# A change to a kernel

A Trainium2 kernel in raw Bass. Each change is traced through the code before it is run; then its result is given, and at the end why.

## The inputs

From the reference program:

~~~python
D_MODEL = 2048
BATCH = 1
SEQ = 256
DEPTH = 2
N_MIXERS = 2
FOX_HEADS = 16
FOX_HEAD_DIM = D_MODEL // FOX_HEADS
RET_HEADS = 8
RET_QK_DIM = D_MODEL // RET_HEADS
RET_V_DIM = 2 * RET_QK_DIM
D_FF = 4 * D_MODEL
Q_BLOCK = 128
RET_CHUNK = 128
RMS_EPS = 1e-6
ROPE_BASE = 10000.0
N_FOX = (DEPTH + 1) // 2
N_RET = DEPTH // 2
kernel_name = "fox_retnet_hybrid_trunk"
_drawn_inputs = setup_inputs
def setup_inputs(seed: int = 0) -> dict:
    key = jax.random.key(seed)
    ks = jax.random.split(key, 24)
    D = D_MODEL
    def w(k, shape, fan_in):
        return jax.random.normal(k, shape, jnp.float32) * (fan_in ** -0.5)
    def gain(k, shape):
        return 1.0 + 0.05 * jax.random.normal(k, shape, jnp.float32)
    fd = FOX_HEADS * FOX_HEAD_DIM
    rk = RET_HEADS * RET_QK_DIM
    rv = RET_HEADS * RET_V_DIM
    return {
        "x": jax.random.normal(ks[0], (BATCH, SEQ, D), jnp.float32),
        "fox_norm": gain(ks[1], (N_FOX, D)),
        "fox_wq": w(ks[2], (N_FOX, D, fd), D),
        "fox_wk": w(ks[3], (N_FOX, D, fd), D),
        "fox_wv": w(ks[4], (N_FOX, D, fd), D),
        "fox_wf": w(ks[5], (N_FOX, D, FOX_HEADS), D),
        "fox_bf": jax.random.uniform(ks[6], (N_FOX, FOX_HEADS), jnp.float32, 1.0, 5.0),
        "fox_wo": w(ks[7], (N_FOX, fd, D), fd),
        "ret_norm": gain(ks[8], (N_RET, D)),
        "ret_wq": w(ks[9], (N_RET, D, rk), D),
        "ret_wk": w(ks[10], (N_RET, D, rk), D),
        "ret_wv": w(ks[11], (N_RET, D, rv), D),
        "ret_wg": w(ks[12], (N_RET, D, rv), D),
        "ret_gn": gain(ks[13], (N_RET, rv)),
        "ret_wo": w(ks[14], (N_RET, rv, D), rv),
        "mlp_norm": gain(ks[15], (DEPTH, D)),
        "mlp_up": w(ks[16], (DEPTH, D, D_FF), D),
        "mlp_down": w(ks[17], (DEPTH, D_FF, D), D_FF),
        "final_norm": gain(ks[18], (D,)),
    }
def setup_inputs(seed=0):
    import zlib
    import numpy as np
    out = dict(_drawn_inputs(seed))
    spreads = {}
    factors = {'ret_gn': 3.155}
    for name, (base, spread) in spreads.items():
        noise = np.random.default_rng([zlib.crc32(name.encode()), seed]).standard_normal(out[name].shape)
        drawn = base * np.exp(spread * noise) if base else spread * noise
        out[name] = __import__('jax').numpy.asarray(drawn.astype(out[name].dtype))
    for name, factor in factors.items():
        out[name] = (out[name] * factor).astype(out[name].dtype)
    return out
~~~

## The kernel

This version passes the check below. Parts that the changes do not touch are left out, as marked.

~~~python
from collections import namedtuple
from contextlib import ExitStack
import concourse.bass as bass
from concourse import mybir
from concourse.alu_op_type import AluOpType as ALU
F32 = mybir.dt.float32
F32R = mybir.dt.float32r
ACT = mybir.ActivationFunctionType
AX_X = mybir.AxisListType.X
P = 128
D = 2048
S = 256
TOKS = S // P
NB = 512
KT = D // P
PER_SLOT = 2
SLOTS = KT // PER_SLOT
SW = PER_SLOT * NB
RAW = 4
QUADS = D // NB
# ... lines 21 to 23 left out
RET_HEADS, RET_QK, RET_V = 8, 256, 512
RET_HALF = RET_HEADS // 2
D_FF = 8192
SUPER = D_FF // D
# ... lines 28 to 30 left out
MLP_BLOCKS = SUPER * 2 * QUADS
# ... lines 32 to 34 left out
PAIRS = MLP_BLOCKS // 2
# ... lines 36 to 39 left out
SEVEN = 7
KT_SEVEN = 4
REST = SLOTS - KT_SEVEN // PER_SLOT
B11, TAU1, TAU3, B21, TAU2, B22, TAU4 = range(SEVEN)
S1, S2, S3, S4 = range(4)
PLAIN_PAIR, SEVEN_PAIR, ONE_BLOCK = range(3)
TILES_OF = (2 * SLOTS, SEVEN + 2 * REST, SLOTS)
# ... lines 47 to 50 left out
def list_units():
    units, at = [], dict(block=FOX_BLOCKS, tiles=0, loads=0, pairs=0, sevens=0, ones=0)
    def add(kind, sums=0, first_bank="acc"):
        units.append(Unit(kind, sums=sums, first_bank=first_bank, **at))
# ... lines 55 to 64 left out
    for half in range(2):
# ... lines 66 to 68 left out
        for _ in range(QUADS // 2):
            add(SEVEN_PAIR, sums + 2 + half)
    mlp(SUPER + 4, SEVEN_PAIR)
    return units
UNITS = list_units()
MLP_TILES = UNITS[PAIRS].tiles
X_SUMS_OF_RET, A_SUMS_OF_RET, X_SUMS_OF_MLP = SUPER + 2, SUPER + 3, SUPER + 5
def mlp_unit(m, i):
    return m * (PAIRS + RET_UNITS) + i
def head_unit(hd):
# ... lines 79 to 86 stand in the diff
        return t
    return {B11: 0, TAU1: 0, TAU3: 1, B21: 3, TAU2: 0, B22: 2, TAU4: 0}.get(t, t - SEVEN + 4)
def last_tile_of_load(u, n):
    if UNITS[u].kind != SEVEN_PAIR:
        return n
    return (TAU4, TAU3, B22, B22)[n] if n < 4 else n - 4 + SEVEN
# ... lines 93 to 99 stand in the diff
    return ALL_TILES[n] if n >= 0 else None
def count_used():
    counts, n = {}, 0
    for u, t in ALL_TILES:
        if t not in (last_tile(u, 0), last_tile(u, 1)):
# ... lines 105 to 108 left out
def place_loads():
    places, filled, holds = {}, [0] * RAW_MLP, [None] * RAW_MLP
    ring = list(range(RAW_MLP))
    for u, unit in enumerate(UNITS):
# ... lines 113 to 116 left out
        for n in range(LOADS_OF[unit.kind]):
            r = ring[0]
            ring = ring[1:] + [r]
            if unit.kind == SEVEN_PAIR and n == 3:
                ring = ring[:-4] + ring[-3:] + ring[-4:-3]
            places[u, n] = r, filled[r], holds[r]
            filled[r] += 1
            holds[r] = u, n
    return places
PLACES = place_loads()
# ... lines 127 to 147 stand in the diff
C_ID, C_TRI, C_ONE, C_MASK = 0, P, 2 * P, 3 * P
C_COS = C_MASK + 3 * P
C_SIN = C_COS + TOKS * P
C_PICK = C_SIN + TOKS * P
C_END = C_PICK + HPG
XT_PIECES = ((0, 2), (2, 4), (4, 8), (8, 12), (12, 16))
# ... lines 154 to 163 left out
    def up(self, name, by=1):
        self.off[name] += by
    def loop(self, eng, n, body, **per_round):
        before, start = dict(self.base), dict(self.off)
# ... lines 168 to 176 left out
def build_trunk(nc, x, x_t, w_stream, gains, gn, wf, bf, consts, decay, out):
    with ExitStack() as ctx:
# ... lines 179 to 191 left out
        stage_both, evac_both = sb("stage", TOKS * NB), sb("evac", TOKS * NB)
        stage, evac = ([part[:, t * NB:(t + 1) * NB] for t in range(TOKS)] for part in (stage_both, evac_both))
# ... lines 194 to 203 left out
        ones = const[:, C_ONE:C_ONE + P]
# ... lines 205 to 258 left out
        def in_toks_and_tiles(part, quad):
            quads = part[:, :].rearrange("p (t d) -> p t d", t=TOKS)[:, :, quad * NB:(quad + 1) * NB]
# ... lines 261 to 264 left out
        acc = [bank(f"acc{t}") for t in range(TOKS)]
        tr_both = ctx.enter_context(nc.psum_tensor("tr", [P, TOKS * NB], F32))
        tr = [tr_both[:, t * NB:(t + 1) * NB] for t in range(TOKS)]
# ... lines 268 to 277 left out
        staged = pair("staged")
# ... lines 279 to 286 left out
        gain_in = sem("gain_in")
# ... lines 288 to 308 left out
        qk_done, qk_out = pair("qk_done"), pair("qk_out")
# ... lines 310 to 322 left out
        x_done, z_done, e_done, w_done = (sem(f"{n}_done") for n in ("x_bank", "z_bank", "e_bank", "w_bank"))
        x_out, z_out, e_out, w_out = (sem(f"{n}_out") for n in ("x_bank", "z_bank", "e_bank", "w_bank"))
# ... lines 325 to 328 left out
        turned, parked, fetched = sem("turned"), sem("parked"), sem("fetched")
# ... lines 330 to 342 left out
        def wait_used(eng, u, t):
            unit = UNITS[u]
            if unit.kind == ONE_BLOCK and t == last_tile(u, 1):
                eng.wait_ge(qk_done[1], unit.ones + 1)
            elif t == last_tile(u, 0):
                eng.wait_ge(z_done, unit.pairs + 1)
            elif t == last_tile(u, 1):
                eng.wait_ge(w_done, unit.pairs + 1)
            else:
                eng.wait_ge(mlp_used, USED[u, t])
        def wait_sum(eng, u, tau):
            eng.wait_ge(sum_made, 4 * UNITS[u].sevens + (TAU1, TAU3, TAU2, TAU4).index(tau) + 1)
        @block.sync
        def _(sp):
# ... lines 357 to 360 left out
            def load_xT(piece):
                first, end = XT_PIECES[piece]
# ... lines 363 to 396 left out
            def load_units():
                for u, unit in enumerate(UNITS):
                    for load in range(LOADS_OF[unit.kind]):
# ... lines 400 to 407 left out
                        sp.dma_start(mlp_raw(u, load), w_stream[unit.block + b, s]).then_inc(mlp_raw_in[r], 16)
# ... lines 409 to 418 left out
        def _(pool):
# ... lines 420 to 432 left out
            def turn(n):
                pool.wait_ge(turned, n + 1)
                pool.dma_start(park[n], stage_both[:, :]).then_inc(parked, 16)
                pool.wait_ge(parked, 16 * (n + 1))
# ... lines 437 to 462 left out
        def _(pe):
            T = Tally("block", "tr0", "tr1", "staged0", "staged1", "group", "ret_head")
            def product(lhs, tok, first, last, fresh=False):
                hi_t, lo_t = lhs
                for s in range(first, last):
                    if s == 0:
                        wait(pe, acc_out[tok], T("block"))
                        if fresh:
                            pe.wait_ge(tr_out[tok], T(f"tr{tok}"))
# ... lines 472 to 485 left out
            def batch(tok, by_act=False, blocks_ago=0):
                if by_act:
                    pe.wait_ge(acc_out[tok], T("block", 1 - blocks_ago))
                else:
                    T.up(f"staged{tok}")
                    pe.wait_ge(staged[tok], T(f"staged{tok}"))
                wait(pe, tr_out[tok], T(f"tr{tok}"))
# ... lines 493 to 506 left out
            xT, aT = (xT_hi, xT_lo), (aT_hi, aT_lo)
# ... lines 508 to 562 left out
            def scores(j):
                b = sc[j % 2]
                if j == 0:
                    pe.wait_ge(cum_out, T("group") + 1)
                    for t in range(TOKS):
                        pe.wait_ge(tr_out[t], T(f"tr{t}"))
# ... lines 569 to 583 left out
            def mix_values(tok, blocks_ago):
                pe.wait_ge(acc_out[tok], T("block", 1 - blocks_ago))
                pe.wait_ge(pT_out, T("group") * HPG)
                wait(pe, tr_out[tok], T(f"tr{tok}"))
# ... lines 588 to 678 left out
            def both_tokens(u, t, lhs, kt, half, start=(False, False)):
                banks = banks_of(u)[2 * half:2 * half + 2]
                dones = qk_done if UNITS[u].kind == ONE_BLOCK else ((x_done, z_done), (e_done, w_done))[half]
                last = t == last_tile(u, half)
                wait_made(u, t)
                for kk in range(PER_SLOT):
                    for tok in range(TOKS):
                        ins = products(banks[tok], *x_part(lhs, tok, kt + kk), mlp_slot(u, t), kk,
                                       start[tok] and kk == 0, last and kk == 1)
                        if last and kk == 1:
                            ins.then_inc(dones[tok], 1)
                if not last:
                    ins.then_inc(mlp_used, 1)
            def wait_turned():
                for t in range(TOKS):
                    pe.wait_ge(tr_out[t], T(f"tr{t}"))
            def skip_staged(count):
                for t in range(TOKS):
                    T.up(f"staged{t}", count)
            def plain_pair(u):
                for t in range(TOKS):
                    pe.wait_ge(acc_out[t], T("block"))
                for t in range(2 * SLOTS):
                    half, s = t // SLOTS, t % SLOTS
                    if half == 0 and s == SLOTS - 2:
                        wait_turned()
# ... lines 705 to 711 stand in the diff
                    pe.wait_ge(turn_out, first_turn + 1)
                pe.wait_ge(e_out if after_block else x_out, unit.pairs)
                block_sum(u, B11, x, lambda kk: x_part(lhs, 0, kk), True, True)
                pe.wait_ge(s_lo, unit.sums)
                wait(pe, v_made, unit.sevens)
                wait(pe, o_out, TOKS * heads_done)
                block_sum(u, TAU1, mix[1], lambda kk: s_part(up, S1, kk), True, True)
                pe.wait_ge(w_out if after_block else z_out, unit.pairs)
                block_sum(u, TAU3, z, lambda kk: s_part(up, S3, kk), True, True)
                pe.wait_ge(t1_out, unit.sevens + 1)
                block_sum(u, B21, x, lambda kk: x_part(lhs, 0, 2 + kk), False, False)
                between(B21)
                wait(pe, u_made, unit.sevens)
                block_sum(u, TAU2, mix[0], lambda kk: s_part(up, S2, kk), True, True)
                between(TAU2)
                if after_block:
                    pe.wait_ge(qk_out[0], unit.ones)
                else:
                    pe.wait_ge(e_out, unit.pairs)
                block_sum(u, B22, e, lambda kk: s_part(up, S4, kk), True, False)
                between(B22)
# ... lines 733 to 755 stand in the diff
                        t = SEVEN + REST + s
                        if tok == 0:
                            wait_made(u, t)
                        for kk in range(PER_SLOT):
                            ins = products(sc[tok], *x_part(aT, tok, KT_SEVEN + s * PER_SLOT + kk), mlp_slot(u, t), kk,
                                           tok == 1 and s == 0 and kk == 0, s == REST - 1 and kk == 1)
# ... lines 762 to 777 stand in the diff
            skip_staged(OF_FOUR)
            def ret_scores(hd):
                for t in range(TOKS):
                    pe.wait_ge(tr_out[t], T(f"tr{t}"))
                q = [qkT[:, dd * S:(dd + 1) * S] for dd in range(2)]
                k = [qkT[:, (2 + dd) * S:(3 + dd) * S] for dd in range(2)]
                for dd in range(2):
                    pe.matmul(tr[0][:, 0:S], k[dd][:, 0:P], q[dd], start=(dd == 0), stop=(dd == 1))
                for dd in range(2):
                    m = pe.matmul(tr[0][:, S:S + P], k[dd][:, P:S], q[dd][:, P:S], start=(dd == 0), stop=(dd == 1))
                m.then_inc(score_done, 1)
            def ret_mix(hd):
                pe.wait_ge(inner_made, hd + 1)
                pe.wait_ge(v_made, UNITS[head_unit(hd) + 1].sevens + 1)
                pe.wait_ge(x_out, UNITS[head_unit(hd) + 1].pairs + 1)
# ... lines 793 to 801 left out
            def query_key_block(hd):
                u = head_unit(hd)
                pe.wait_ge(x_out, UNITS[u].pairs)
                pe.wait_ge(z_out, UNITS[u].pairs)
                for s in range(SLOTS):
                    if hd == 0 and s == SLOTS - 2:
                        wait_turned()
                    elif hd == 0 and s % 2 == 0:
                        pe.wait_ge(turn_out, RET_NORM_AT + 1 + s // 2)
# ... lines 811 to 815 left out
            def value_gate_pair(hd):
                def between(t):
                    if t == TAU2:
                        own()
                    if t == TAU4:
                        pending()
                    if t == SEVEN + 2:
                        ret_scores(hd)
                    if t == SEVEN + REST + 2:
                        ret_mix(hd)
                seven_pair(head_unit(hd) + 1, xT, between, after_block=True, heads_done=hd)
            def wo_pair(half, n):
                def between(t):
                    if n == 0 and t == SEVEN:
                        own()
                    if n == 0 and t == SEVEN + 1:
                        pending()
# ... lines 833 to 842 left out
        def _(act):
# ... lines 844 to 857 left out
            def batch_hi(tok, dst, quad):
                T.up(f"tr{tok}")
                act.wait_ge(tr_done[tok], T(f"tr{tok}"))
                act.activation(dst[:, bass.ds(quad * NB + tok * D, NB)], tr[tok][:, :],
                               ACT.Copy).then_inc(tr_hi[tok], 1)
            def batch_qk(tok, dst):
                act.wait_ge(tr_done[tok], T(f"tr{tok}", 1))
                act.activation(dst.rearrange("p (j s) -> p j s", j=4)[:, :, tok * P:(tok + 1) * P],
                               tr[tok][:, :].rearrange("p (j s) -> p j s", j=4), ACT.Copy).then_inc(tr_out[tok], 1)
                T.up(f"tr{tok}")
            def acc_to(tok, dst, func, scale):
                act.wait_ge(acc_done[tok], T("block", 1))
                act.activation(dst, acc[tok][:, :], func, scale=scale).then_inc(acc_out[tok], 1)
# ... lines 871 to 875 left out
            def roots():
                T.up("norm")
                act.wait_ge(mean_made, T("norm"))
# ... lines 879 to 961 left out
            for t in range(TOKS):
                act.wait_ge(acc_done[t], 1)
                act.activation(stage[t][:, :], mix[t][:, :], ACT.Copy, scale=factor(t, rstd)).then_inc(acc_out[t], 1)
# ... lines 965 to 1004 left out
            def adds_before_mlp():
                add_block(0, normed=True, batches=True)
                act.activation(mlp_parts[0], tr[1][:, :], ACT.Copy).then_inc(full_out, 1)
                T.loop(act, QUADS - 2, lambda n: add_block(n + 1, normed=True, batches=True),
                       block=1, tr0=1, tr1=1, squared=2)
            def hi(u, t):
                before = tile_at(u, t, RING)
                slot = mlp_slot(u, t)
                if before:
                    wait_used(act, *before)
                elif slot == SLOTS - 1:
                    act.wait_ge(acc_done[1], T("block", 1))
                else:
                    act.wait_ge(w_used, T("block") * (SLOTS - 1) + (slot + 1))
                if UNITS[u].kind == SEVEN_PAIR and t in (TAU1, TAU3, TAU2, TAU4):
                    wait_sum(act, u, t)
                else:
                    wait_landed(act, u, load_of(u, t))
                act.activation(w_hi[:, slot * SW:(slot + 1) * SW], mlp_raw(u, load_of(u, t)),
                               ACT.Copy).then_inc(mlp_hi, 1)
            def s_high(count, up, sums=mlp_sums):
                act.wait_ge(s_made, count)
                act.activation(w_hi[:, s_cols(up)], sums, ACT.Copy).then_inc(s_hi, 1)
            def copy_full(u, parts=mlp_parts):
                wait(act, u_made, UNITS[u].sevens)
                act.activation(parts[0], tr[1][:, :], ACT.Copy).then_inc(full_out, 1)
# ... lines 1031 to 1037 left out
                act.activation(parts[3], banks_of(u)[1][:, :], ACT.Copy).then_inc(p7_out, 1)
            def squared_relu(tok, done, bank, out, count, n=0):
                act.wait_ge(done, count)
                wait(act, turned, n)
                act.wait_ge(tr_out[tok], T(f"tr{tok}"))
# ... lines 1043 to 1054 stand in the diff
            def turn_hi(n, dst, quad):
                act.wait_ge(fetched, GRID * 16 * (n + 1))
                act.activation(in_toks_and_tiles(dst, quad), fetched_tiles, ACT.Copy).then_inc(turn_hi_made, 1)
            def first_pair():
                u, n = mlp_unit(0, 0), QUADS - 1
# ... lines 1060 to 1062 left out
                s_high(1, True)
# ... lines 1064 to 1082 left out
            def high_v0(hd):
                u = head_unit(hd) + 1
                act.wait_ge(x_done, UNITS[u].pairs + 1)
                high_v(hd, 0, banks_of(u)[0][:, :])
            def high_v1(hd):
                act.wait_ge(z_out, UNITS[head_unit(hd) + 1].pairs + 1)
                high_v(hd, 1, ret_parts[1])
            def squares_of_o(hd):
                act.wait_ge(mixed, hd + 1)
                for t in range(TOKS):
                    act.activation(gate_r[t], mix[t][:, :], ACT.Square, accum_out=gsum[:, t:t + 1]).then_inc(gsq, 1)
# ... lines 1094 to 1100 left out
            def silu(hd, tok):
                act.wait_ge((e_out, w_out)[tok], UNITS[head_unit(hd) + 1].pairs + 1)
                act.activation(gate_r[tok], ret_parts[2 + tok], ACT.Silu,
                               scale=factor(tok, rstd)).then_inc(silu_made[tok], 1)
            def seven_pair(u, now, was, quad, p_quad, hd=None, sums_made=0, new_sums=0, turn=None, own_turn=0):
                unit = UNITS[u]
# ... lines 1107 to 1121 stand in the diff
                hi(u, TAU1)
                hi(u, TAU3)
# ... lines 1124 to 1142 stand in the diff
                if was_head:
                    silu(hd, 0)
                    silu(hd, 1)
                copy_p7(u)
# ... lines 1147 to 1153 stand in the diff
                if was_normed:
# ... lines 1155 to 1185 stand in the diff
                       else "up" if (i - 1) % 4 < 2 else "down")
                new_sums = (0, X_SUMS_OF_MLP - 1)[m] + 1 + (i - 1) // 4 + 1 if (i - 1) % 4 == 0 else 0
# ... lines 1188 to 1194 stand in the diff
                if hd == 0:
                    square_of_h(0, QUADS - 2, x_out, done)
                    hi(u, 0)
                    square_of_h(1, QUADS - 2, z_out, done)
                    for t in range(1, 6):
                        hi(u, t)
                    square_of_h(0, QUADS - 1, e_out, done)
                    hi(u, 6)
                    square_of_h(1, QUADS - 1, w_out, done)
# ... lines 1204 to 1223 left out
            def value_gate_pair(hd):
                u = head_unit(hd) + 1
                turned, quad = (xT_hi, QUADS - 1) if hd == 0 else (aT_hi, hd % RET_HALF - 1)
                new_sums = hd % RET_HALF == 1
# ... lines 1228 to 1246 left out
                for t in range(TOKS):
                    act.wait_ge(qk_done[t], hd + 1)
                    act.activation(evac[t][:, :], banks_of(u - 1)[t][:, :], ACT.Copy,
                                   scale=factor(t, rstd)).then_inc(qk_out[t], 1)
# ... lines 1251 to 1265 left out
            def wo_pair(half, n):
# ... lines 1267 to 1271 left out
                else:
                    seven_pair(u, "wo", "normed", 2, 0, sums_made=A_SUMS_OF_RET + 1, new_sums=X_SUMS_OF_MLP,
                               turn=MLP_NORM_AT)
# ... lines 1275 to 1290 left out
            act.wait_ge(mean_made, T("norm", 1))
# ... lines 1292 to 1304 left out
        def _(dve):
# ... lines 1306 to 1316 left out
            def batch_lo(tok, dst_hi, dst_lo, quad):
                T.up(f"hi{tok}")
                dve.wait_ge(tr_hi[tok], T(f"hi{tok}"))
                c = bass.ds(quad * NB + tok * D, NB)
                dve.tensor_tensor(dst_lo[:, c], tr[tok][:, :], dst_hi[:, c].bitcast(F32),
                                  ALU.subtract).then_inc(tr_out[tok], 1)
            def gained(tok, quad, dst=stage):
                dve.tensor_tensor(dst[tok][:, :], h[:, bass.ds(quad * NB + tok * D, NB)],
                                  gain[:, bass.ds(quad * NB, NB)], ALU.mult).then_inc(staged[tok], 1)
            def mean_squares():
                T.up("norm")
                dve.wait_ge(squared, T("norm") * TOKS * QUADS)
                step(dve.tensor_reduce(mean_sq, sumsq.rearrange("p (t n) -> p t n", t=TOKS), AX_X, ALU.add))
                dve.tensor_scalar(mean_eps, mean_sq, 1.0 / D, EPS, ALU.mult, ALU.add).then_inc(mean_made, 1)
                dve.wait_ge(mean_made, T("norm"))
# ... lines 1332 to 1346 left out
            dve.memset(stage[0][:, 0:S], 0.0).then_inc(warm_set, 1)
# ... lines 1348 to 1455 left out
            def add(tok, n):
                dve.wait_ge(acc_done[tok], T("block", 1))
                h_cols = h[:, bass.ds(n * NB + tok * D, NB)]
                dve.tensor_tensor(h_cols, acc[tok][:, :], h_cols, ALU.add).then_inc(acc_out[tok], 1)
# ... lines 1460 to 1488 left out
            def s_low(count, up, sums=mlp_sums):
                dve.wait_ge(s_hi, count)
                c = s_cols(up)
                dve.tensor_tensor(w_lo[:, c], sums, w_hi[:, c].bitcast(F32), ALU.subtract).then_inc(s_lo, 1)
            def adds_before_mlp():
                dve.wait_ge(gain_in, T("norm") * 16)
# ... lines 1495 to 1542 left out
            def add_bank(tok, quad, bank, done, out, count, scaled=True):
                dve.wait_ge(done, count)
                dve.wait_ge(folded, T("folded"))
                if scaled:
                    ins = dve.scalar_tensor_tensor(h_quad(tok, quad), bank[:, :], inv_ms[:, tok:tok + 1],
                                                   h_quad(tok, quad), ALU.mult, ALU.add)
                else:
                    ins = dve.tensor_tensor(h_quad(tok, quad), bank[:, :], h_quad(tok, quad), ALU.add)
                ins.then_inc(out, 1)
            def gained_after(tok, quad, out, count, dst=tr):
                dve.wait_ge(out, count)
                gained(tok, quad, dst)
            def turn_blocks(n):
                for t in range(TOKS):
                    dve.wait_ge(staged[t], STAGED[n])
                wait(dve, parked, 16 * n)
                dve.transpose(stage_both[:, :].rearrange("p (b m r) -> p m b r", b=GRID, r=TB),
                              tr_both[:, :].rearrange("p (m b c) -> p m b c", b=GRID, c=TB)).then_inc(turned, 1)
            def turn_lo(n, dst_hi, dst_lo, quad):
                dve.wait_ge(turn_hi_made, n + 1)
                dve.tensor_tensor(in_toks_and_tiles(dst_lo, quad), fetched_tiles,
                                  in_toks_and_tiles(dst_hi, quad).bitcast(F32), ALU.subtract).then_inc(turn_out, 1)
            def turned_sums(n):
                s = [mlp_sums[:, k * 2 * P:(k + 1) * 2 * P].rearrange("p (j a r) -> p j a r", j=2, a=GRID)
                     for k in range(4)]
                (a11, a12), (a21, a22) = ([fetched_tiles[:, t, j:j + 2] for j in (0, 2)] for t in range(TOKS))
                dve.wait_ge(fetched, GRID * 16 * (n + 1))
                step(dve.tensor_tensor(s[S1], a21, a22, ALU.subtract))
                step(dve.tensor_tensor(s[S2], a11, s[S1], ALU.subtract))
                dve.tensor_tensor(s[S3], a11, a21, ALU.subtract)
                dve.tensor_tensor(s[S4], a12, s[S2], ALU.subtract).then_inc(s_made, 1)
            def sum_to(dst, bank, part, done, out, count):
                dve.wait_ge(done, count)
                dve.tensor_tensor(dst, bank[:, :], part, ALU.add).then_inc(out, 1)
            def low_v(hd, tok, src):
                dve.wait_ge(v_hi_made[tok], hd + 1)
                dve.scalar_tensor_tensor(v_lo[tok], src, rstd[:, tok:tok + 1], v_hi[tok].bitcast(F32),
                                         ALU.mult, ALU.subtract).then_inc((x_out, v_low_made)[tok], 1)
# ... lines 1581 to 1596 left out
            def gated_out(hd, tok):
                dve.wait_ge(gated[tok], hd + 1)
                dve.wait_ge(o_out, TOKS * (hd + 1))
                dve.tensor_tensor(stage[tok][:, :], evac[tok][:, :], gate_r[tok], ALU.mult).then_inc(staged[tok], 1)
            def u_part(u, parts):
                wait_used(dve, u, TAU2)
# ... lines 1603 to 1624 left out
            def seven_pair(u, now, was, quad, p_quad, hd=None, normed=False, new_sums=0, end=False, turn=None,
                           own_turn=0):
                unit = UNITS[u]
                dst = (xT_hi, xT_lo) if was == "normed" else (aT_hi, aT_lo)
                q, done = unit.sevens, unit.pairs
                _, u_sum, v_sum, g_sum = mlp_parts
                up = now == "up"
# ... lines 1632 to 1655 stand in the diff
                tau4(u)
                if was_head:
                    inverse_of_o(hd)
                if was_up:
                    dve.wait_ge(turned, turn + 1)
                    sum_to(tr[0], sc[0], v_sum, e_done, e_out, done)
                if was_residual:
                    add_bank(0, p_quad + 1, sc[0], e_done, e_out, done, was_scaled)
                if was_head:
                    gate_sum(hd, 0)
                lo(u, B22)
                if was_up:
                    sum_to(tr[1], sc[1], g_sum, w_done, w_out, done)
                if was_residual:
# ... lines 1670 to 1676 stand in the diff
                lo(u, TAU4)
                if was_normed and not end:
                    gained_after(1, p_quad + 1, w_out, done, stage if by_pe else tr)
                if turn is not None and not by_pe:
                    turn_blocks(turn + 1)
                lo(u, 7)
                if was_head:
                    gated_out(hd, 0)
                lo(u, 8)
# ... lines 1686 to 1710 stand in the diff
                if was_head:
# ... lines 1712 to 1717 stand in the diff
                lo(u, 14)
# ... lines 1719 to 1737 stand in the diff
                was = ("plain up" if m == 0 and i == 1 else "normed" if i in (0, PAIRS - 1)
                       else "up" if (i - 1) % 4 < 2 else "down")
                new_sums = (0, X_SUMS_OF_MLP - 1)[m] + 1 + (i - 1) // 4 + 1 if (i - 1) % 4 == 0 else 0
                if m == 0 and i == PAIRS - 1:
# ... lines 1742 to 1748 stand in the diff
                e = evac[tok][:, :].rearrange("p (m f d) -> p m f d", m=2, f=2)
                o = stage[tok][:, :].rearrange("p (m f d) -> p m f d", m=2, f=2)
                r = [rot[:, k * S:(k + 1) * S].rearrange("p (m d) -> p m d", m=2) for k in range(4)]
                cos, sin = (const[:, c + tok * P:c + (tok + 1) * P].unsqueeze(1).broadcast_to([P, 2, P])
                            for c in (C_COS, C_SIN))
# ... lines 1754 to 1758 left out
                dve.tensor_tensor(o[:, :, 1, :], r[2], r[3], ALU.add).then_inc(staged[tok], 1)
# ... lines 1760 to 1765 left out
            def query_key_block(hd):
                u = head_unit(hd)
                done = UNITS[u].pairs
                if hd == 0:
# ... lines 1770 to 1778 left out
                    dve.wait_ge(parked, 16 * (RET_NORM_AT + 3))
# ... lines 1780 to 1807 left out
            def value_gate_pair(hd):
                u = head_unit(hd) + 1
                turned, quad = ((xT_hi, xT_lo), QUADS - 1) if hd == 0 else ((aT_hi, aT_lo), hd % RET_HALF - 1)
                new_sums = hd % RET_HALF == 1
                turns = hd != RET_HALF and not new_sums
# ... lines 1813 to 1835 left out
                dve.wait_ge(staged[0], staged_by_mlp + 2 * hd + 1)
# ... lines 1837 to 1878 left out
            dve.wait_ge(gain_in, 16 * 4)
            dve.wait_ge(mlp_lo, len(ALL_TILES))
            for t in range(TOKS):
                dve.wait_ge((x_out, z_out)[t], done)
                for n in range(QUADS - 1):
                    final_gain(t, n)
            dve.wait_ge(squared, T("norm") * TOKS * QUADS + TOKS * (QUADS - 1))
# ... lines 1886 to 1888 left out
            for t in range(TOKS):
                col = slice(t, t + 1)
                add_bank(t, QUADS - 1, sc[t], (e_done, w_done)[t], (e_out, w_out)[t], done)
                dve.wait_ge((e_out, w_out)[t], done)
# ... lines 1893 to 1899 left out
def weight_stream(fox_wk, fox_wq, fox_wv, fox_wo, ret_wq, ret_wk, ret_wv, ret_wg, ret_wo, mlp_up, mlp_down):
    import numpy as np
    stream = np.empty((BLOCKS, SLOTS, P, PER_SLOT, NB), np.float32)
    count = 0
# ... lines 1904 to 1923 left out
    for half in range(2):
# ... lines 1925 to 1935 left out
def shape_constants():
# ... lines 1937 to 1945 left out
    half = RET_QK // 2
# ... lines 1947 to 1991 left out
~~~

## The check

Each version is built for the chip and then run in the instruction-level simulator with its race detector on. The run must end, and the outputs must be finite and agree with the reference within bounds. A version can fail by a data race, a semaphore race, a deadlock, NaN or inf, wrong values, a read of memory that it has not written, or a refusal by the build. The simulator fills memory that was never written with NaN and refuses most reads of bytes that still belong to an earlier tile.

## Change 1, to the kernel above

~~~diff
--- before.py
+++ after.py
@@ -79,8 +79,19 @@
     return PAIRS + hd // RET_HALF * HALF_UNITS + hd % RET_HALF * 2
 def wo_unit(half, n):
     return PAIRS + half * HALF_UNITS + 2 * RET_HALF + n
+LATE = {mlp_unit(m, i) for m in range(2) for i in range(2, PAIRS, 4)}
+LATE_REST = 2
+def rest_of(u, r):
+    if u not in LATE:
+        return r // REST, r % REST
+    early = REST - LATE_REST
+    if r < 2 * early:
+        return r // early, r % early
+    return (r - 2 * early) // LATE_REST, early + (r - 2 * early) % LATE_REST
 def last_tile(u, half):
     kind = UNITS[u].kind
+    if u in LATE and not half:
+        return TILES_OF[kind] - 1 - LATE_REST
     return TILES_OF[kind] - 1 - (0 if half or kind == ONE_BLOCK else (REST if kind == SEVEN_PAIR else SLOTS))
 def load_of(u, t):
     if UNITS[u].kind != SEVEN_PAIR:
@@ -93,7 +104,10 @@
 def block_and_slot(u, n):
     if UNITS[u].kind != SEVEN_PAIR:
         return n // SLOTS, n % SLOTS
-    return ((0, 0), (1, 0), (1, 1), (0, 1))[n] if n < 4 else ((n - 4) // REST, (n - 4) % REST + 2)
+    if n < 4:
+        return ((0, 0), (1, 0), (1, 1), (0, 1))[n]
+    half, s = rest_of(u, n - 4)
+    return half, s + 2
 ALL_TILES = [(u, t) for u, unit in enumerate(UNITS) for t in range(TILES_OF[unit.kind])]
 def tile_at(u, t, back):
     n = UNITS[u].tiles + t - back
@@ -127,21 +141,21 @@
 TB = 32
 GRID = P // TB
 OF_FOUR = QUADS - 1
-RET_NORM_AT = SUPER * OF_FOUR
+RET_NORM_AT = SUPER * QUADS
 MLP_NORM_AT = RET_NORM_AT + OF_FOUR
 UPS_AT = (0, MLP_NORM_AT + OF_FOUR)
-TURNS = UPS_AT[1] + SUPER * OF_FOUR
+TURNS = UPS_AT[1] + SUPER * QUADS
 def turn_of_pair(m, i):
     if i == 0:
         return MLP_NORM_AT + 2 if m else None
     if i == PAIRS - 1:
         return None if m else RET_NORM_AT
-    return UPS_AT[m] + (i - 1) // 4 * OF_FOUR + (i - 1) % 4 * 2 if (i - 1) % 4 < 2 else None
+    return UPS_AT[m] + (i - 1) // 4 * QUADS + (i - 1) % 4 * 2 if (i - 1) % 4 < 2 else None
 def list_staged():
     staged, of_turn = QUADS, []
-    for quads in (SUPER * QUADS + QUADS, 2 * RET_HEADS, QUADS + SUPER * QUADS):
-        if quads != 2 * RET_HEADS:
-            of_turn += [staged + q + 1 for q in range(quads) if q % QUADS < OF_FOUR]
+    ups = SUPER * QUADS
+    for quads, turns in ((ups, ups), (QUADS, OF_FOUR), (2 * RET_HEADS, 0), (QUADS, OF_FOUR), (ups, ups)):
+        of_turn += [staged + q + 1 for q in range(turns)]
         staged += quads
     return of_turn
 STAGED = list_staged()
@@ -705,7 +719,8 @@
                     both_tokens(u, t, xT, s * PER_SLOT, half, (s == 0, s == 0))
                     if t == 1:
                         pending()
-            def seven_pair(u, lhs, between, turned=False, after_block=False, heads_done=0, end=False, first_turn=None):
+            def seven_pair(u, lhs, between, turned=False, after_block=False, heads_done=0, end=False, first_turn=None,
+                           turns=0):
                 unit, up = UNITS[u], lhs is xT
                 x, z, e, w = banks_of(u)
                 if first_turn is not None:
@@ -733,23 +748,22 @@
                 pe.wait_ge(p7_out, unit.sevens + 1)
                 block_sum(u, TAU4, z, lambda kk: x_part(lhs, 1, 2 + kk), False, False)
                 between(TAU4)
-                for s in range(REST):
-                    if turned and s == REST - 2:
+                for r in range(2 * REST):
+                    half, s = rest_of(u, r)
+                    if (half, s) == (1, 0):
+                        if after_block:
+                            pe.wait_ge(qk_out[1], unit.ones)
+                        else:
+                            pe.wait_ge(w_out, unit.pairs)
+                        if end:
+                            one_token_at_a_time(u)
+                            return
+                    if half == 0 and turned and s == REST - 2:
                         wait_turned()
-                    if first_turn is not None and s in (0, 2):
+                    if half == 0 and s % 2 == 0 and s // 2 + 1 < turns:
                         pe.wait_ge(turn_out, first_turn + 2 + s // 2)
-                    both_tokens(u, SEVEN + s, lhs, KT_SEVEN + s * PER_SLOT, 0)
-                    between(SEVEN + s)
-                if after_block:
-                    pe.wait_ge(qk_out[1], unit.ones)
-                else:
-                    pe.wait_ge(w_out, unit.pairs)
-                if end:
-                    one_token_at_a_time(u)
-                    return
-                for s in range(REST):
-                    both_tokens(u, SEVEN + REST + s, lhs, KT_SEVEN + s * PER_SLOT, 1, (False, s == 0))
-                    between(SEVEN + REST + s)
+                    both_tokens(u, SEVEN + r, lhs, KT_SEVEN + s * PER_SLOT, half, (False, (half, s) == (1, 0)))
+                    between(SEVEN + r)
             def one_token_at_a_time(u):
                 for tok in range(TOKS):
                     for s in range(REST):
@@ -762,16 +776,16 @@
                     ins.then_inc((e_done, w_done)[tok], 1)
             def mlp_pair(m, i):
                 was_up, was_normed = i % 4 == 2, m == 1 and i == 0
-                first_turn = UPS_AT[m] + i // 4 * OF_FOUR if was_up else MLP_NORM_AT if was_normed else None
-                if first_turn is not None:
-                    skip_staged(OF_FOUR)
+                first_turn = UPS_AT[m] + i // 4 * QUADS if was_up else MLP_NORM_AT if was_normed else None
+                turns = QUADS if was_up else OF_FOUR if was_normed else 0
+                skip_staged(turns)
                 def between(t):
-                    if was_up and t == B21 or was_normed and t == TAU2:
+                    if was_normed and t == TAU2:
                         own()
-                    if was_up and t == B22 or was_normed and t == TAU4:
+                    if was_normed and t == TAU4:
                         pending()
-                seven_pair(mlp_unit(m, i), xT if i % 4 < 2 else aT, between, turned=first_turn is not None,
-                           heads_done=RET_HEADS * m, end=m == 1 and i == PAIRS - 1, first_turn=first_turn)
+                seven_pair(mlp_unit(m, i), xT if i % 4 < 2 else aT, between, turned=was_normed,
+                           heads_done=RET_HEADS * m, end=m == 1 and i == PAIRS - 1, first_turn=first_turn, turns=turns)
             plain_pair(mlp_unit(0, 0))
             for i in range(1, PAIRS):
                 mlp_pair(0, i)
@@ -1043,12 +1057,12 @@
                 act.activation(tr[tok], bank[:, :], ACT.Relu).then_inc(out, 1)
                 act.wait_ge(out, count)
                 act.activation(tr[tok], tr[tok], ACT.Square).then_inc(staged[tok], 1)
-            def squared_relu_of_sum(tok, out, count, dst=tr):
+            def squared_relu_of_sum(tok, out, count):
                 act.wait_ge(out, count)
                 T.up("relu")
                 act.activation(tr[tok], tr[tok], ACT.Relu).then_inc(relu_made, 1)
                 act.wait_ge(relu_made, T("relu"))
-                act.activation(dst[tok], tr[tok], ACT.Square).then_inc(staged[tok], 1)
+                act.activation(tr[tok], tr[tok], ACT.Square).then_inc(staged[tok], 1)
             def square_of_h(tok, quad, out, count):
                 act.wait_ge(out, count)
                 square(tok, quad, junk[:, :])
@@ -1107,15 +1121,16 @@
                 done = unit.pairs
                 dst = xT_hi if was == "normed" else aT_hi
                 was_plain, was_up, was_normed, was_head = (was == k for k in ("plain up", "up", "normed", "head"))
-                by_pe = turn is not None and now == ("up" if was_normed else "down")
+                by_pe = was_normed and now == "up"
                 if was_up:
                     squared_relu_of_sum(1, z_out, done)
-                if was_normed:
+                late_norm = was_normed and u - 1 in LATE
+                if was_normed and not late_norm:
                     square_of_h(0, p_quad, x_out, done)
                 if was_head:
                     high_v0(hd)
                 hi(u, B11)
-                if was_normed:
+                if was_normed and not late_norm:
                     square_of_h(1, p_quad, z_out, done)
                 if was_head:
                     high_v1(hd)
@@ -1124,19 +1139,21 @@
                 if was_head:
                     squares_of_o(hd)
                 hi(u, B21)
+                if late_norm:
+                    square_of_h(0, p_quad, x_out, done)
                 if was_head:
                     root_of_o(hd)
                 hi(u, TAU2)
+                if late_norm:
+                    square_of_h(1, p_quad, z_out, done)
                 if was_head:
                     scaled_o(hd)
                 hi(u, B22)
                 copy_t1(u, sums_made)
                 if was_plain:
                     squared_relu(0, e_done, sc[0], e_out, done, turn + 1)
-                if was_up and by_pe:
-                    act.wait_ge(parked, 16 * (turn + 1))
                 if was_up:
-                    squared_relu_of_sum(0, e_out, done, stage if by_pe else tr)
+                    squared_relu_of_sum(0, e_out, done)
                 hi(u, TAU4)
                 if done > 1:
                     act.wait_ge(w_out, done)
@@ -1147,7 +1164,7 @@
                 if was_plain:
                     squared_relu(1, w_done, sc[1], w_out, done, turn + 1)
                 if was_up:
-                    squared_relu_of_sum(1, w_out, done, stage if by_pe else tr)
+                    squared_relu_of_sum(1, w_out, done)
                 if was_normed:
                     square_of_h(0, p_quad + 1, e_out, done)
                 hi(u, 7)
@@ -1155,31 +1172,36 @@
                     square_of_h(1, p_quad + 1, w_out, done)
                 hi(u, 8)
                 hi(u, 9)
-                if was_up and by_pe:
+                hi(u, 10)
+                if by_pe:
                     batch_hi(0, dst, p_quad + 1)
-                hi(u, 10)
-                if was_normed and by_pe:
-                    batch_hi(0, dst, p_quad + 1)
-                if turn is not None:
+                if turn is not None and not late_norm:
                     turn_hi(turn, dst, p_quad)
                 hi(u, 11)
-                if was_up and by_pe:
-                    batch_hi(1, dst, p_quad + 1)
                 hi(u, 12)
                 if was_head:
                     batch_hi(0, aT_hi, QUADS - 1)
                     batch_hi(1, aT_hi, QUADS - 1)
-                if new_sums:
+                if new_sums and not late_norm:
                     s_high(new_sums, was_normed)
-                if was_normed and by_pe:
+                if by_pe:
                     batch_hi(1, dst, p_quad + 1)
-                for t in range(13, 18):
-                    hi(u, t)
-                if turn is not None and not by_pe:
+                hi(u, 13)
+                if late_norm and turn is not None:
+                    turn_hi(turn, dst, p_quad)
+                hi(u, 14)
+                hi(u, 15)
+                if late_norm and new_sums:
+                    s_high(new_sums, was_normed)
+                hi(u, 16)
+                hi(u, 17)
+                if turn is not None and not by_pe and not late_norm:
                     turn_hi(turn + 1, dst, p_quad + 1)
                 if now == "up":
                     squared_relu(0, x_done, acc[0], x_out, done + 1, own_turn)
                 hi(u, 18)
+                if late_norm and turn is not None:
+                    turn_hi(turn + 1, dst, p_quad + 1)
             def mlp_pair_of(m, i):
                 u = mlp_unit(m, i)
                 was = ("plain up" if m == 0 and i == 1 else "normed" if i in (0, PAIRS - 1)
@@ -1188,7 +1210,7 @@
                 if m == 0 and i == PAIRS - 1:
                     new_sums = X_SUMS_OF_RET
                 seven_pair(u, "up" if i % 4 < 2 else "down", was, i % 2 * 2, (i - 1) % 2 * 2, new_sums=new_sums,
-                           turn=turn_of_pair(m, i), own_turn=UPS_AT[m] + i // 4 * OF_FOUR + i % 4 * 2)
+                           turn=turn_of_pair(m, i), own_turn=UPS_AT[m] + i // 4 * QUADS + i % 4 * 2)
             def query_key_block(hd):
                 u = head_unit(hd)
                 done = UNITS[u].pairs
@@ -1632,24 +1654,35 @@
                 scaled = now == "down"
                 was_plain, was_up, was_normed, was_head = (was == k for k in ("plain up", "up", "normed", "head"))
                 was_residual = was in ("down", "wo", "normed")
-                by_pe = turn is not None and now == ("up" if was_normed else "down")
+                by_pe = was_normed and now == "up"
                 was_scaled = was == "down" or was_normed and now == "down"
                 if was_head:
                     low_v0_and_sum(hd)
-                if was_residual:
+                was_late = u - 1 in LATE
+                late_norm = was_normed and was_late
+                if was_residual and not was_late:
                     add_bank(1, p_quad, acc[1], z_done, z_out, done, was_scaled)
                 lo(u, B11)
                 if was_head:
                     low_v1(hd)
                 tau13(u)
-                if was_normed and not end:
+                if was_normed and not end and not late_norm:
                     gained_after(1, p_quad, z_out, done)
                 lo(u, TAU1)
                 tau2(u)
-                if turn is not None and not was_plain:
+                if turn is not None and not was_plain and not late_norm:
                     turn_blocks(turn)
                 lo(u, TAU3)
+                if was_late:
+                    add_bank(0, p_quad, acc[0], x_done, x_out, done, was_scaled)
+                    add_bank(1, p_quad, acc[1], z_done, z_out, done, was_scaled)
+                if late_norm and not end:
+                    dve.wait_ge(gain_in, T("norm") * 16)
+                    gained_after(0, p_quad, x_out, done)
+                    gained_after(1, p_quad, z_out, done)
                 lo(u, B21)
+                if late_norm and turn is not None:
+                    turn_blocks(turn)
                 if was_head:
                     mean_of_o(hd)
                 lo(u, TAU2)
@@ -1670,7 +1703,7 @@
                     add_bank(1, p_quad + 1, sc[1], w_done, w_out, done, was_scaled)
                 if was_head:
                     gate_sum(hd, 1)
-                if was_normed and by_pe:
+                if by_pe:
                     dve.wait_ge(parked, 16 * (turn + 1))
                 if was_normed and not end:
                     gained_after(0, p_quad + 1, e_out, done, stage if by_pe else tr)
@@ -1686,25 +1719,21 @@
                 if was_head:
                     gated_out(hd, 1)
                 lo(u, 9)
-                if was_up and by_pe:
-                    batch_lo(0, *dst, p_quad + 1)
                 u_part(u, mlp_parts)
                 lo(u, 10)
-                if was_normed and by_pe:
+                if by_pe:
                     batch_lo(0, *dst, p_quad + 1)
                 v_part(u, mlp_parts)
-                if new_sums:
+                if new_sums and not late_norm:
                     turned_sums(turn)
-                if turn is not None:
+                if turn is not None and not late_norm:
                     turn_lo(turn, *dst, p_quad)
                 lo(u, 11)
-                if was_up and by_pe:
-                    batch_lo(1, *dst, p_quad + 1)
                 g_part(u, mlp_parts)
                 lo(u, 12)
-                if was_normed and by_pe:
+                if by_pe:
                     batch_lo(1, *dst, p_quad + 1)
-                if new_sums:
+                if new_sums and not late_norm:
                     s_low(new_sums, was_normed)
                 if was_normed and up:
                     norm_for_mlp()
@@ -1712,6 +1741,9 @@
                     batch_lo(0, aT_hi, aT_lo, QUADS - 1)
                     batch_lo(1, aT_hi, aT_lo, QUADS - 1)
                 lo(u, 13)
+                if late_norm and turn is not None:
+                    turned_sums(turn)
+                    turn_lo(turn, *dst, p_quad)
                 dve.wait_ge(g_made, q + 1)
                 if not up:
                     fold(1, quad, u_sum, scaled)
@@ -1719,19 +1751,23 @@
                 if not up:
                     fold(0, quad + 1, v_sum, scaled)
                 lo(u, 15)
+                if late_norm and new_sums:
+                    s_low(new_sums, was_normed)
                 if not up:
                     fold(1, quad + 1, g_sum, scaled)
                 lo(u, 16)
                 lo(u, 17)
-                if turn is not None and not by_pe:
+                if turn is not None and not by_pe and not late_norm:
                     turn_lo(turn + 1, *dst, p_quad + 1)
                 if up:
                     wait(dve, turned, own_turn)
                     sum_to(tr[1], acc[1], u_sum, z_done, z_out, done + 1)
-                else:
+                elif u not in LATE:
                     add_bank(0, quad, acc[0], x_done, x_out, done + 1, scaled)
                 lo(u, 18)
-                if normed:
+                if late_norm and turn is not None:
+                    turn_lo(turn + 1, *dst, p_quad + 1)
+                if normed and u not in LATE:
                     dve.wait_ge(gain_in, T("norm") * 16)
                     gained_after(0, quad, x_out, done + 1)
             def mlp_pair(m, i):
@@ -1742,7 +1778,7 @@
                     new_sums = X_SUMS_OF_RET
                 seven_pair(mlp_unit(m, i), "up" if i % 4 < 2 else "down", was, i % 2 * 2, (i - 1) % 2 * 2,
                            normed=m == 0 and i >= PAIRS - 2, new_sums=new_sums, end=m == 1 and i == PAIRS - 1,
-                           turn=turn_of_pair(m, i), own_turn=UPS_AT[m] + i // 4 * OF_FOUR + i % 4 * 2)
+                           turn=turn_of_pair(m, i), own_turn=UPS_AT[m] + i // 4 * QUADS + i % 4 * 2)
             staged_by_mlp = QUADS + SUPER * QUADS + QUADS
             def rotated(hd, tok):
                 dve.wait_ge(qk_out[tok], hd + 1)
~~~

### Trace

1. Hunks in order.
 - Index helpers: `LATE`, `LATE_REST`, `rest_of`; `last_tile` and `block_and_slot` follow them.
 - Turn constants: `RET_NORM_AT`, `TURNS`, `turn_of_pair`, `list_staged`.
 - PE `seven_pair`: one loop over `2 * REST`; `turn_out` waits by `turns`; PE `mlp_pair`: `own`/`pending` dropped for `was_up`.
 - ACT: `squared_relu_of_sum` always writes `tr`; `by_pe` narrowed; `late_norm` moves squares, `turn_hi`, `s_high`; `own_turn`.
 - DVE: the same for `turn_blocks`, `turn_lo`, `turned_sums`, `s_low`; `add_bank(0, ...)` of a LATE pair moves into the following pair.

2. Tile order. REST = 6, a seven pair has 19 tiles, and LATE pairs have i = 2, 6, 10, 14. With early = 4, r = 0..3 gives half 0 s 0..3; r = 4..7 gives half 1 s 0..3; r = 8, 9 gives half 0 s 4, 5; r = 10, 11 gives half 1 s 4, 5. Tiles 15, 16 end half 0 and 17, 18 end half 1. `last_tile(u, 0)` = 19 - 1 - 2 = 16 and `last_tile(u, 1)` = 18. They match, and `count_used`, `wait_used` and `both_tokens` all call `last_tile`.

3. Do the loads carry the weights of those tiles? `load_of` for t >= 7 is t - 3, and `rest_of(u, n - 4)` with n - 4 = t - 7 = r gives the PE's own (half, s). Slot s + 2 covers kt 4 + 2s, which equals `KT_SEVEN + s * PER_SLOT`. Every pairing agrees, tile 15 included: half 0, slot 6, kt 12.

4. Does interleaving halves break accumulation? x and z stay open while e and w fill. e was opened by B22 (`True, False`), and w opens with tok 1 at (1, 0), r = 4, after `pe.wait_ge(w_out, unit.pairs)`. `add_bank` pairs x, z with `acc` and e, w with `sc`, separate banks. The Trainium skill's PSUM page limits `first_mm` clearing to one 2 KiB bank, so opening w cannot clear x or z. Flags hold.

5. Turn numbering. RET_NORM_AT = 16, MLP_NORM_AT = 19, `UPS_AT` = (0, 22), TURNS = 38. `list_staged` yields 16 + 3 + 0 + 3 + 16 = 38. i = 1 has turn 0, i = 2 has turn 2, i = 5 has 4, i = 6 has 6, i = 14 has 14 and 15. `STAGED[2]` is 4 + 3 = 7. The second ups begin at 4 + 16 + 4 + 16 + 4 = 44, so `STAGED[22]` = 45. One staged increment per quad and token stays; `skip_staged(4)` replaces three skips plus one in `batch`. Tallies `tr` and `hi` lose the same batches on PE, ACT and DVE.

6. PE reads of aT in i = 2. first_turn = 0: wait 1 before B11, then r = 0 waits 2, r = 2 waits 3, r = 8 (s = 4) waits 4. Quads 1, 2, 3 begin at kt 4, 8, 12, so each is covered; half 1 at r = 4..7 reads only quads 1 and 2. For m = 1, i = 0, turns = 3 gives 20, 21, 22 and `wait_turned` guards quad 3 at s = 4.

7. Can that r = 8 wait deadlock? `turn_lo(turn + 1)` follows `lo(u, 17)`, and `turn_hi` follows `hi(u, 17)`. `hi(u, 17)` needs tile 17 - RING used, while PE stands before tile 15 with 14 done, so RING >= 3 suffices. The ring is likely not that short, though its definition is left out. DVE folds before it need g_made and SBUF parts, formed from early products. Raw slots are recycled by earlier loads. No cycle appears.

8. The tr path in i = 2. DVE does `turn_blocks(2)` before `lo(u, TAU3)`, then waits `turned` >= 3 before `sum_to(tr[0], ...)`. ACT waits e_out or w_out, applies Relu, waits relu_made, squares in place, increments staged. `turn_blocks(3)` waits staged and parked 16 * 3 before reading tr and overwriting stage. In-place PSUM activation is already used for tr, and operands are F32. The removed `parked` wait on ACT guarded its stage writes, which are gone.

9. Next users of tr: i = 4 ends with ACT waiting turned >= own_turn = 4 and DVE waiting the same, so turn 3 has been read. m = 1, i = 0 has own_turn 22, meaning turn 21 read; batches there are covered by `tr_out`.

10. Moved `add_bank`. In i = 3, PE waits x_out >= unit.pairs before B11. DVE reaches both adds after `lo(u, TAU3)`, tile 2. Does anything before them need B11 of this pair? `lo` 0..2 reuse slots of earlier tiles; `tau13` and `tau2` form weight sums from raw loads 0..2, with bodies left out; no printed wait points at B11's product. ACT runs `hi` 0..3 without x_out. x_done of the LATE pair arrives at its tile 16. One x_out increment per pair remains. The scale is True in both forms: was is "down", or "normed" with now "down".

11. i = 15, m = 0 (late_norm, turn 16). DVE adds, waits gain_in, runs both `gained_after` into tr; turn 15 was read from tr earlier on DVE. `turn_blocks(16)` comes after `lo(u, B21)`. ACT squares wait x_out and z_out after `hi` B21 and TAU2; DVE needs only `hi` through TAU3 for those adds. `turned_sums` then `turn_lo(16)` follow `lo` 13, `turn_hi(16)` follows `hi` 13: `turned_sums` and `turn_hi(16)` wait on `fetched`, and `turn_lo(16)` waits on ACT's `turn_hi(16)`. `turned_sums` precedes `turn_lo`, whose turn_out frees the fetched tiles. `s_high` after `hi` 15 and `s_low` after `lo` 15 line up.

12. Second turn of that pair: `gained_after(…, p_quad + 1, …)` follows `turn_blocks(16)` on DVE; `turn_lo(17)` follows `lo` 18 and `turn_hi(17)` follows `hi` 18. The query-key block waits turn_out 17, 18, 19, and parked 16 * 19 before staging again. Counts agree. The pool's fetch wait is left out.

13. m = 1, i = 15: turn is None, so guarded calls vanish; end skips gained. PE returns at (1, 0), r = 6, after w_out. Its own x add stays, since u is not LATE. Would head unit 16 see `u - 1 in LATE`? Unit 15 is not in the set.

14. Forecast: no fault found. The riskiest access is the PE read of aT quad 3 at tile 15, closed by `pe.wait_ge(turn_out, first_turn + 2 + s // 2)` at s = 4. The remaining doubt sits in the pool turn loop and ring size, both left out. The version is expected to pass.

Verdict before the run: it passes the check (chance of passing: 82 in 100).

### Result

The version passed the check. It also gave the right result on a Trainium2 chip.

## Why change 1 passed

A near version deadlocked:

~~~text
DeadlockException: Deadlock detected!
simulate(): machine quiescent with 12 timeline(s) still parked — deadlock:
  Core 0: ACT waits for DVE, DVE waits for ACT.
  The program has branches, so an instruction said to be still to come may never run.
  Core 0: ACT is stuck at I-16225 (EventSemaphore, just before kernel.py:887): x_bank_out (Sem200) is 14 and must be >= 15. DVE I-20424 (TensorScalarPtr, kernel.py:1555) would add 1, but comes 11 instructions after I-20404, where DVE is stuck; 29 more instructions would add to it.
[cut]
~~~

From that version to this one (the hunks that bear on the fault; 7 others are left out):

~~~diff
--- before.py
+++ after.py
@@ -1125,10 +1125,11 @@
                 if was_up:
                     squared_relu_of_sum(1, z_out, done)
-                if was_normed:
+                late_norm = was_normed and u - 1 in LATE
+                if was_normed and not late_norm:
                     square_of_h(0, p_quad, x_out, done)
                 if was_head:
                     high_v0(hd)
                 hi(u, B11)
-                if was_normed:
+                if was_normed and not late_norm:
                     square_of_h(1, p_quad, z_out, done)
                 if was_head:
@@ -1139,7 +1140,11 @@
                     squares_of_o(hd)
                 hi(u, B21)
+                if late_norm:
+                    square_of_h(0, p_quad, x_out, done)
                 if was_head:
                     root_of_o(hd)
                 hi(u, TAU2)
+                if late_norm:
+                    square_of_h(1, p_quad, z_out, done)
                 if was_head:
                     scaled_o(hd)
@@ -1652,9 +1667,9 @@
                     low_v1(hd)
                 tau13(u)
-                if was_normed and not end:
+                if was_normed and not end and not late_norm:
                     gained_after(1, p_quad, z_out, done)
                 lo(u, TAU1)
                 tau2(u)
-                if turn is not None and not was_plain:
+                if turn is not None and not was_plain and not late_norm:
                     turn_blocks(turn)
                 lo(u, TAU3)
@@ -1662,5 +1677,11 @@
                     add_bank(0, p_quad, acc[0], x_done, x_out, done, was_scaled)
                     add_bank(1, p_quad, acc[1], z_done, z_out, done, was_scaled)
+                if late_norm and not end:
+                    dve.wait_ge(gain_in, T("norm") * 16)
+                    gained_after(0, p_quad, x_out, done)
+                    gained_after(1, p_quad, z_out, done)
                 lo(u, B21)
+                if late_norm and turn is not None:
+                    turn_blocks(turn)
                 if was_head:
                     mean_of_o(hd)
@@ -1740,5 +1766,7 @@
                     add_bank(0, quad, acc[0], x_done, x_out, done + 1, scaled)
                 lo(u, 18)
-                if normed:
+                if late_norm and turn is not None:
+                    turn_lo(turn + 1, *dst, p_quad + 1)
+                if normed and u not in LATE:
                     dve.wait_ge(gain_in, T("norm") * 16)
                     gained_after(0, quad, x_out, done + 1)
~~~

The delicate place is the pair after the last LATE pair of the first MLP, unit 15. Its x bank is now added inside it: `add_bank(0, p_quad, acc[0], x_done, x_out, done, was_scaled)` comes after `lo(u, TAU3)`. Every reader of that sum must come later, on either queue.

ACT keeps this order: with `late_norm` it skips the squares around `hi(u, B11)` and issues them after `hi(u, B21)` and `hi(u, TAU2)`. DVE skips the end-of-pair `gained_after` through `if normed and u not in LATE`, and runs both `gained_after` calls after both adds.

The near version put `square_of_h(0, p_quad, x_out, done)` before `hi(u, B11)`. There done is 15, which fits the message: ACT needs x_bank_out >= 15, finds 14, and DVE's TensorScalarPtr I-20424 is still ahead. DVE must pass `lo` of that pair's first tiles before the add, and those likely need the `hi` tiles behind ACT's wait.

By the code, DVE blocked itself even before those tiles. Unit 14 ended in `gained_after(0, quad, x_out, done + 1)`, a wait for 15 ahead of its own add, and `gained_after(1, ...)` preceded the z add. The cut message does not say what I-20404 waits for. The deciding rule comes from code and message: an in-order queue cannot pass a wait whose increment needs a later instruction.

The trace in hindsight. The forecast was right. Steps 10 and 11 decided it: step 10 checked that nothing printed before the moved adds needs x_out, and step 11 placed ACT's squares behind the `hi` tiles that those adds need, and both `gained_after` calls behind the adds. That is the order the near version lacked, though step 11 did not mention the dropped end-of-pair `gained_after` of unit 14.

Recounted: turns 38, `STAGED[2]` 7, `STAGED[22]` 45, last tiles 16 and 18, parked 16 * 19.

Step 7 rested on the unseen ring size, step 10 on the left-out bodies of `tau13` and `tau2`, step 12 on the left-out pool fetch wait, and step 5's tallies partly on left-out lines. The pass settles these doubts for this schedule in the simulator, and the chip result was right too.

To carry over. When an accumulator add moves into a later stage of an in-order queue, list every wait on the semaphore it increments, on its own queue and on the others, and check that none stands before work which that add itself needs.
